# A change to a kernel

A Trainium2 kernel in Tile. Each change is traced through the code before it is run; then its result is given, and at the end why.

## The inputs

From the reference program:

~~~python
D_MODEL = 1024
BATCH = 1
SEQ = 512
DEPTH = 1
D_POOL = D_MODEL // 2
POOL_WINDOWS = (2, 4, 8, 16)
N_POOL_GROUPS = len(POOL_WINDOWS)
POOL_GROUP_DIM = D_POOL // N_POOL_GROUPS
V_HEAD_DIM = 64
N_HEADS = (D_MODEL // 2) // V_HEAD_DIM
D_ATTN = N_HEADS * V_HEAD_DIM
D_MIX = D_POOL + D_ATTN
QK_NOPE_DIM = 64
QK_ROPE_DIM = 32
QK_DIM = QK_NOPE_DIM + QK_ROPE_DIM
Q_LORA_RANK = D_MODEL // 4
KV_LORA_RANK = D_MODEL // 8
ROPE_THETA = 10000.0
Q_BLOCK = 128
D_IN_PROJ = D_POOL + Q_LORA_RANK + KV_LORA_RANK + QK_ROPE_DIM
N_EXPERTS = 32
TOP_K = 4
D_EXPERT = D_MODEL
SWIGLU_ALPHA = 1.702
SWIGLU_LIMIT = 7.0
MOE_BLOCK = 128
RMS_EPS = 1e-6
H_A = 4
DK_A = 128
DV_A = 128
W_A = H_A * DV_A
CONV_W = 4
CHUNK = 64
H_B = 4
R_KV = 128
DV_B = 128
W_B = H_B * DV_B
H_IDX = 8
D_IDX = 64
TOPK_MAX = 256
N_BUCKETS = 32
MAX_EXACT = 16
MAX_DIST = 128
EPS = 1e-6
SPLITS = (3 * W_A, W_A, H_A, H_A, H_B * R_KV, R_KV, W_B, H_IDX * D_IDX, D_IDX, H_IDX)
D_IN = 3792
def setup_inputs(seed=0):
    out = dict(first_inputs(seed))
    for name, value in second_inputs(seed + 1).items():
        if name != "x":
            out[name + "_2"] = value
    return out
def setup_inputs(seed=0):
    import zlib
    import numpy as np
    out = dict(_drawn_inputs(seed))
    spreads = {}
    factors = {'b_gate_up': 8.0,
     'b_down': 8.0,
     'b_ada_2': 4.433,
     'g_gdn_2': 14.35,
     'g_kv_2': 8.0,
     'rel_bias_2': 2.917,
     'g_post_2': 3.882}
    for name, (base, spread) in spreads.items():
        noise = np.random.default_rng([zlib.crc32(name.encode()), seed]).standard_normal(out[name].shape)
        drawn = base * np.exp(spread * noise) if base else spread * noise
        out[name] = __import__('jax').numpy.asarray(drawn.astype(out[name].dtype))
    for name, factor in factors.items():
        out[name] = (out[name] * factor).astype(out[name].dtype)
    return out
~~~

## The kernel

This version passes the check below. Parts that the changes do not touch are left out, as marked.

~~~python
import math
from contextlib import ExitStack
import ml_dtypes
import numpy as np
import concourse.bass as bass
import concourse.tile as tile
from concourse import mybir
F32 = mybir.dt.float32
BF = mybir.dt.bfloat16
I32 = mybir.dt.int32
F32R = mybir.dt.float32r
U32 = mybir.dt.uint32
AF = mybir.ActivationFunctionType
ALU = mybir.AluOpType
PSUM = bass.MemoryType.PSUM
# ... lines 16 to 49 left out
def _masks2():
# ... lines 51 to 54 left out
    for s in (1, 2, 4, 8, 16, 32):
        r.append((k // (2 * s) == m // (2 * s)) & (k // s % 2 == 1) & (m // s % 2 == 0))
# ... lines 57 to 89 left out
def layout(inputs):
# ... lines 91 to 130 left out
    wo2 = f("w_out_2")[0]
    parts = [small, *biq, bk[0], bk[1], bv[0], bv[1], bq[0], bq[1], *bqb, bk[2], bk[3], bv[2], bv[3], bq[2], bq[3],
             *bz, *bzb, wo2]
# ... lines 134 to 162 left out
def expert_plan():
# ... lines 164 to 166 left out
    while any(pools.values()):
# ... lines 168 to 171 left out
        order.append(pools[pick].pop(0))
        pe += pick - 2.7
    return order, caps
def build(tc, ia, out, dbg=None):
    nc = tc.nc
    ctx = ExitStack()
    V, A, G, T, S = nc.vector, nc.scalar, nc.gpsimd, nc.tensor, nc.sync
    mul, add, sub, mx, mn = ALU.mult, ALU.add, ALU.subtract, ALU.max, ALU.min
    def dump(name, src):
        if dbg is not None and name in dbg:
            S.dma_start(dbg[name], src)
    def bcast(ap, n=128):
        return bass.AP(tensor=ap.tensor, offset=ap.offset, ap=[[0, n], *list(ap.ap)[1:]])
    with ctx:
        cp = ctx.enter_context(tc.tile_pool(name="cp", bufs=1))
        wr = ctx.enter_context(tc.tile_pool(name="wr", bufs=2))
        xw = ctx.enter_context(tc.tile_pool(name="xw", bufs=2))
        vctx = ExitStack()
        mid = vctx.enter_context(tc.tile_pool(name="mid", bufs=1))
        vr = vctx.enter_context(tc.tile_pool(name="vr", bufs=3))
# ... lines 192 to 198 left out
        x3d = nc.dram_tensor("x3_rows", (512, 1024), F32).ap()
# ... lines 200 to 229 left out
        rings = {"w": wr, "x": xw, "v": vr, "u": ur, "z": zr}
# ... lines 231 to 234 left out
        def which(i, eng=S):
            if i < 2:
                return slice(i, i + 1)
# ... lines 238 to 257 left out
        def rows_of(i, turn, ng, cols, place, pool, bank, gates=None):
# ... lines 259 to 263 left out
            split = (slice(0, 2), slice(2, 6)) if gates else (slice(0, 6),)
# ... lines 265 to 300 left out
        w2t = {}
        def load_w2(c):
            w = wr.tile([128, 8, 512], F32, name="w2", tag="w")
# ... lines 304 to 309 left out
            w2t[c] = w
        with tc.tile_pool(name="t1", bufs=1) as tp, tc.tile_pool(name="ps1", bufs=1, space=PSUM) as ps:
            k4 = lambda name: tp.tile([128, 1024], F32, name=name, tag="k4", bufs=3)
            t2k = lambda name: tp.tile([128, 512], F32, name=name, tag="s2k", bufs=4)
            pmm = lambda name="pmm": ps.tile([128, 512], F32, name=name, tag="mm", bufs=3)
            ptp = lambda: ps.tile([128, 4, 128], F32, name="ptp", tag="tp", bufs=3)
            nh = _COLS["g_attn"][0] + 8
            S.dma_start(cpk[:, :nh], ia["cpk"][:, :nh])
            winb = wr.tile([128, 8, 416], F32, name="winb", tag="w")
            wina = wr.tile([128, 8, 512], F32, name="wina", tag="w")
            xb = xw.tile([128, 4096], F32, name="xb", tag="x")
            ws = xw.tile([128, 4096], F32, name="ws", tag="x")
# ... lines 322 to 327 left out
            posb = t2k("posb").bitcast(I32)
            S.dma_start(posb, bcast(ia["pos"]))
            post = tp.tile([128, 4], I32, name="post")
# ... lines 331 to 338 left out
            wrt = tp.tile([128, 8, 32], F32, name="wrt")
            S.dma_start(wrt, ia["w_router"])
            brt = tp.tile([128, 32], F32, name="brt")
# ... lines 342 to 345 left out
            sq = tp.tile([128, 1024], BF, name="sqj")
            ssq = tp.tile([128, 4], F32, name="ssq")
            rr = tp.tile([128, 4], F32, name="rr")
# ... lines 349 to 379 left out
            kr = tp.tile([128, 4, 32], F32, name="kr", tag="sa")
            kro = tp.tile([128, 4, 32], F32, name="kro", tag="sb")
            krt = tp.tile([128, 4, 16], F32, name="krt")
            krx = latb[:, 1536:2048].rearrange("p (t a b) -> p t a b", t=4, a=4)
            def latent(t):
# ... lines 385 to 387 left out
                ms = tp.tile([128, 2], F32, name="ms", bufs=2)
# ... lines 389 to 392 left out
                A.activation(kr[:, t], p[:, 384:416], AF.Copy)
                V.tensor_scalar(lat[t][:, :256], p[:, :256], ms[:, 0:1], None, op0=mul)
                V.tensor_scalar(lat[t][:, 256:], p[:, 256:384], ms[:, 1:2], None, op0=mul)
            def trans_lat(t):
# ... lines 397 to 399 left out
                sl = slice(128 * t, 128 * t + 128)
                A.activation(qnT[:, 0, sl], p[:, 0], AF.Copy, scale=C("g_q_a")[:, 0:1])
                A.activation(qnT[:, 1, sl], p[:, 1], AF.Copy, scale=C("g_q_a")[:, 1:2])
# ... lines 403 to 405 left out
            cs = kk
            cst = cs[:, 512:].rearrange("p (t i) -> p t i", t=4)
            snt = sn[:, 512:].rearrange("p (t i) -> p t i", t=4)
            tab = [ws[:, 3584:], scr[:, :512]]
            def rope_1():
                posf = tp.tile([128, 4], F32, name="posf")
# ... lines 412 to 418 left out
                V.tensor_scalar(kk, kk, MAGIC, None, op0=sub)
# ... lines 420 to 426 left out
                A.activation(cs, ang, AF.Sin, scale=0.5)
            def rope_2():
                V.tensor_tensor(cs, cs, cs, op=mul)
                V.tensor_scalar(cs, cs, -2.0, 1.0, op0=mul, op1=add)
                G.memset(tab[0][0:64], SCL)
                G.memset(tab[1][64:128], SCL)
                for i, o in ((0, 64), (1, 0)):
                    V.tensor_scalar(tab[i][o:o + 32], cs[o:o + 32, :512], SCL, None, op0=mul)
                    V.tensor_scalar(tab[i][o + 32:o + 64], sn[o + 32:o + 64, :512], C("sgncol")[o + 32:o + 64], SCL,
                                    op0=mul, op1=mul)
            def rope_k():
                V.tensor_tensor(kro[:, :, :16], kr[:, :, :16], cst, op=mul)
                V.tensor_tensor(krt, kr[:, :, 16:], snt, op=mul)
                V.tensor_tensor(kro[:, :, :16], kro[:, :, :16], krt, op=sub)
# ... lines 441 to 449 left out
            def bias_rows():
# ... lines 451 to 453 left out
                for hf in range(2):
                    p = pmm()
                    T.matmul(p[:4, :320], boh[:, 640:644], boh[:, 320 * hf:320 * hf + 320], start=True, stop=True)
                    A.activation(frs[:, 320 * hf:320 * hf + 320], p[:4, :320], AF.Copy)
# ... lines 458 to 463 left out
            def bias_flip(h):
                b = tbr.pop(h)
                for k in range(2):
                    p = pmm()
                    T.matmul(p, flip, b[:, k], start=True, stop=True)
                    A.activation(b[:, k], p, AF.Copy)
                S.dma_start(tbd[:, 1024 * h:1024 * h + 1024], b.rearrange("p h x -> p (h x)"))
            mix = [None]
            bps = tp.tile([128, 4], F32, name="bps")
            gsc = tp.tile([128, 4], F32, name="gsc")
            pst = ps.tile([128, 8], F32, name="pst", tag="sm", bufs=1)
            srcs = {}
            def feat(g):
# ... lines 477 to 480 left out
                A.activation(u[:, 16:], p, AF.Copy)
# ... lines 482 to 490 left out
            def diff(g):
                u = up[g]
                V.scalar_tensor_tensor(u[:, 16:], srcs[g][:, 16:], 2.0 ** -(g + 1), u[:, 16:], op0=mul, op1=sub)
            def pool(g):
                p = pmm()
                T.matmul(p, wpool[:, g], up[g][:, 16:], start=True, stop=True)
                q = t2k("sqp")
                A.activation(q, p, AF.Square, scale=C("pool_scale")[:, g:g + 1], bias=bps[:, g:g + 1])
                V.tensor_scalar(mix[0][:, g], p, C("b_pool")[:, g:g + 1], gsc[:, g:g + 1], op0=add, op1=mul)
# ... lines 500 to 504 left out
            sc = tp.tile([128, 8], F32, name="sc")
            adas = {}
            def load_ada(n):
                c, b = divmod(n, 3)
# ... lines 509 to 516 left out
            def mod_step():
                n = nmod[0]
                nmod[0] += 1
                c, b = divmod(n, 3)
# ... lines 521 to 527 left out
            def mod_sum():
# ... lines 529 to 535 left out
                for hf in range(2):
                    sl = slice(512 * hf, 512 * hf + 512)
# ... lines 538 to 542 left out
            def load_wout(i):
                w = wr.tile([128, 4, 1024], F32, name="wo", tag="w")
                S.dma_start(w, ia["w_out"][:, 4 * i:4 * i + 4])
                wout.append(w)
            def keys(i):
                p = pmm()
                T.matmul(p, wkv[:, 128 * i:128 * i + 128], kvT, start=True, stop=True)
                A.activation(KT[0:64, 2 * i], p[0:64], AF.Copy)
                A.activation(KT[64:128, 2 * i + 1], p[64:128], AF.Copy)
# ... lines 552 to 558 left out
            def value(t):
                p = pmm()
                T.matmul(p, kvT[:, 128 * t:128 * t + 128], wkv[:, 512:], start=True, stop=True)
                A.activation(vv[:, t], p, AF.Copy)
            norms, sct = {}, {}
            def scores(n):
                h, i = divmod(n, 4)
# ... lines 566 to 569 left out
                st = tp.tile([128, 4], F32, name="st", bufs=5)
                V.tensor_reduce(st[:, 0:1], p[:, :w], axis=mybir.AxisListType.X, op=mx, negate=True)
                return p, st, w
            def expo(n, p, st, w):
                e = t2k("pe")
# ... lines 575 to 581 left out
            def trans(n):
                h, i = divmod(n, 4)
# ... lines 584 to 587 left out
                A.activation(pts[:, h % 2, :i + 1, 128 * i:128 * i + 128], p[:, :i + 1], AF.Copy)
            def pv(pr):
# ... lines 590 to 594 left out
                A.activation(mix[0][:, 4 + pr], p, AF.Copy, scale=C("g_out_attn")[:, pr:pr + 1])
                q = t2k("sqa")
# ... lines 597 to 628 left out
            p4 = tp.tile([128, 1], F32, name="p4")
# ... lines 630 to 668 left out
            mix[0] = vr.tile([128, 8, 512], F32, name="mix", tag="v")
            LAG = 3
            between = {0: [lambda: value(2)], 1: [lambda: value(3)], 2: [lambda: keys(1)], 10: [lambda: keys(2)],
                       18: [lambda: keys(3)]}
            for h in range(2, 8):
                between.setdefault(4 * h - 5, []).append(lambda h=h: query(h))
# ... lines 675 to 677 left out
            for n in range(32 + LAG + 2):
# ... lines 679 to 684 left out
                if n >= LAG and (n - LAG) % 8 == 0 and n > LAG:
                    q = pv((n - LAG) // 8 - 1)
                    sums.append(lambda q=q: pv_sum(q))
                if n == 1:
                    diff(0)
                if n == LAG:
                    mods(24 - nmod[0])
                    mod_sum()
                if LAG <= n < 32 + LAG:
                    trans(n - LAG)
# ... lines 695 to 698 left out
                if n % 2 == 0 and n < 8:
                    q = pool(3 - n // 2)
                    sums.append(lambda g=3 - n // 2, q=q: pool_sum(g, q))
# ... lines 702 to 705 left out
                if n == 24:
                    x1b = xw.tile([128, 4096], F32, name="x1b", tag="x")
# ... lines 708 to 713 left out
            rp = tp.tile([128, 8], F32, name="rp")
            V.tensor_scalar(rp, pst, 1 / 512.0, EPS, op0=mul, op1=add)
            rpo = tp.tile([128, 8], F32, name="rpo")
            rstd(rpo[:, :4], rp[:, :4])
            rstd(rpo[:, 4:], rp[:, 4:])
            rr2 = tp.tile([128, 4], F32, name="rr2")
# ... lines 720 to 722 left out
            small4 = lambda name, n, dt=F32, tag=None: tp.tile([128, 4, n], dt, name=name, tag=tag or name)
# ... lines 724 to 727 left out
            tv = tp.tile([128, 4, 8], F32, name="tv")
            ntv = tp.tile([128, 4], F32, name="ntv")
            def out_part(t, part):
                pp = [pmm() for _ in range(2)]
                for c in range(4):
                    for hf in range(2):
                        T.matmul(pp[hf], mix[0][:, 4 * part + c, 128 * t:128 * t + 128], wout[part][:, c, 512 * hf:512 * hf + 512],
                                 start=c == 0, stop=c == 3)
                for hf in range(2):
                    o = x1[t][:, 512 * hf:512 * hf + 512]
                    V.scalar_tensor_tensor(o, pp[hf], rpo[:, 4 * part + t:4 * part + t + 1], o, op0=mul, op1=add)
# ... lines 739 to 749 left out
            def trans_x1(t):
                xTs[t] = k4("xT").rearrange("p (c s) -> p c s", c=8)
                for hf in range(2):
# ... lines 753 to 757 left out
                    else:
                        A.activation(xTs[t][:, 4 * hf:4 * hf + 4], p, AF.Copy)
# ... lines 760 to 798 left out
            gs = tp.tile([128, 4], F32, name="gs")
            gr = small4("gr", 1)
            def gates_0():
# ... lines 802 to 808 left out
                V.tensor_tensor(gr, gd[:, :, 0:1], R[:, :, 0:1, 2], op=sub)
                V.tensor_copy(R[:, :, 0:1, 3], gr)
                V.tensor_tensor(R[:, :, 0:1, 4], gr, R[:, :, 0:1, 3], op=sub)
            prep_a(0, tp, pmm, gates_0)
            V.scalar_tensor_tensor(key, pc[:32, :1], 32.0, C("kadd")[:32], op0=mul, op1=add)
            prep_r(0, pmm)
            dump("modT", modT)
            dump("gpost", gpost)
            dump("mix", mix[0])
            dump("lg", lg)
            dump("gd", gd)
            if dbg is not None and "hd" in dbg:
                S.dma_start(dbg["hd"], hdram[:512])
        with tc.tile_pool(name="mo", bufs=1) as mp, \
                tc.tile_pool(name="ps2", bufs=1, space=PSUM) as ps:
# ... lines 824 to 828 left out
            hgs.append(mp.tile([128, 1024], F32, name="hg1"))
            A.activation(hgs[1], C("pcol").to_broadcast([128, 1024]), AF.Copy, scale=0.0)
# ... lines 831 to 842 left out
            def slot(key):
                pieces[key].append(pieces[key].pop(0))
# ... lines 845 to 885 left out
            def act_t(a):
# ... lines 887 to 890 left out
                A.activation(aT, p, AF.Copy)
                return aT
            def down(i, g, aT, p, cs):
                st = ST[i]
                for c in cs:
# ... lines 896 to 900 left out
                if cs[-1] < 7:
# ... lines 902 to 910 left out
                st["scat"].append(d)
            def beyond():
# ... lines 913 to 921 left out
                V.tensor_tensor(cn, p[:, :32], C("caps"), op=sub)
                V.tensor_scalar(cn, cn, 0.0, 15.5, op0=mx, op1=add)
                V.tensor_scalar(un, cn, 1 / 32.0, MAGIC, op0=mul, op1=add)
                V.tensor_scalar(un, un, MAGIC, None, op0=sub)
# ... lines 926 to 931 left out
                V.tensor_tensor(un, ue, un, op=sub)
                V.tensor_copy(nu, ue[:1, 31:32])
                ep = mp.tile([128, 4, 32], F32, name="ep")
                V.tensor_tensor(EE, Rk, C("caps")[:, None, :].to_broadcast([128, 4, 32]), op=sub)
# ... lines 936 to 939 left out
            def places_1():
# ... lines 941 to 946 left out
                A.activation(gT, pg[:32].rearrange("p t s -> p (t s)"), AF.Copy)
# ... lines 948 to 964 left out
            def places_3():
# ... lines 966 to 974 left out
                V.tensor_tensor(gr, Gp, R[:, :, :, 2], op=sub)
                V.tensor_copy(R[:, :, :, 3], gr)
                V.tensor_tensor(R[:, :, :, 4], gr, R[:, :, :, 3], op=sub)
# ... lines 978 to 981 left out
            for i in range(NEXP):
# ... lines 983 to 1007 left out
                for n, (g, h) in enumerate(seq):
                    for kc in range(4 + 2 * h, 6 + 2 * h):
# ... lines 1010 to 1014 left out
                        if kc == 6 and g:
                            aTs.append(act_t(acts[g - 1]))
# ... lines 1017 to 1020 left out
                    if h:
                        acts.append(act(i, g, pg[g]))
                more(6 * i + 13)
                if i == 0:
# ... lines 1025 to 1028 left out
                    for h in range(2):
                        for g in range(ng):
                            if h == 0 and g == ng - 1:
                                aTs.append(act_t(acts[-1]))
                            down(i, g, aTs[g], ps_[g], range(4 * h, 4 * h + 4))
                        more(14 + h)
                else:
                    for g in range(ng):
                        last = g == ng - 2
                        down(i, g, aTs[g], p_ := bank("pdn")[:, :256], range(5))
                        if last:
                            aTs.append(act_t(acts[-1]))
# ... lines 1041 to 1045 left out
            with tc.For_i(0, nunits, 1):
# ... lines 1047 to 1060 left out
                V.tensor_tensor(gv, zs[:, :, 1], rv[:, :, 2], op=sub)
                V.tensor_copy(rv[:, :, 3], gv)
                V.tensor_tensor(rv[:, :, 4], gv, rv[:, :, 3], op=sub)
# ... lines 1064 to 1088 left out
            if dbg is not None and "yd" in dbg:
                S.dma_start(dbg["yd"], ydram[:2048])
                dump("perm", perm)
        vctx.close()
        with tc.tile_pool(name="t2", bufs=1) as tp, tc.tile_pool(name="ps3", bufs=1, space=PSUM) as ps:
            f32 = lambda name, shape, tag=None, bufs=1: tp.tile([128, *shape], F32, name=name, tag=tag or name, bufs=bufs)
# ... lines 1095 to 1100 left out
                def matmul(o, lhsT, rhs, **kw):
                    n = int(np.prod(rhs.shape[1:]))
                    clock[0] += max(0.1, n * (1 if rhs.dtype in (BF, F32R) else 4) / 2400.0)
                    return T.matmul(o, lhsT, rhs, **kw)
# ... lines 1105 to 1108 left out
            E = Tensor
            def weave(threads):
                live = [[g_, 0.0] for g_ in threads]
                while live:
                    best = None
                    for th_ in live:
                        r = th_[1]
                        if callable(r):
                            if not r():
                                continue
                            th_[1] = r = clock[0]
                        if r <= clock[0]:
                            best = th_
                            break
                        if best is None or r < best[1]:
                            best = th_
                    clock[0] = max(clock[0], best[1])
                    r = next(best[0], "end")
                    if r == "end":
                        live.remove(best)
                    else:
                        best[1] = r if callable(r) else clock[0] + (r or 0.0)
            junk_ = tp.tile([128, 512], BF, name="junk")
            junk = lambda: junk_
            junk2 = tp.tile([128, 1024], BF, name="junk2", tag="kT0")
            t2k = lambda name, shape=(512,): f32(name, list(shape), "k2", 5)
            d8 = lambda name, tag: f32(name, [2048], tag)
            xa = [d8("xa", "dA"), d8("xb", "dB")]
            xt = [xa[t // 2][:, 1024 * (t % 2):1024 * (t % 2) + 1024] for t in range(4)]
            gfin = w2t[0][:, :, 256:384]
# ... lines 1139 to 1143 left out
            cb2 = tp.tile([128, 1024], BF, name="cb2")
# ... lines 1145 to 1147 left out
            xnb = d8("xnb", "e0")
            h2h = tp.tile([128, 8, 512], F32R, name="h2h", tag="h2")
            wx8 = xw.tile([128, 4, 2, 4, 128], F32R, name="wx8", tag="x")
            h2l = xw.tile([128, 8, 512], F32R, name="h2l", tag="x")
            hfs = [f32("hfa", [8, 256], "kg"), f32("hfb", [8, 256], "attnT")]
# ... lines 1153 to 1155 left out
            xgs = [d8("xga", "uu"), d8("xgb", "wT")]
# ... lines 1157 to 1161 left out
            def keeps():
                for t in range(4):
                    yield 10.0
                    A.activation(xg[t], xg[t], AF.Copy, scale=ssq[:, t, 2:3])
                    S.dma_start(x3d[128 * t:128 * t + 128], xg[t])
# ... lines 1167 to 1181 left out
            def small(t):
                p = mm()
                for c in range(8):
                    T.matmul(p[:, :208], hf_[t][:, c], w2t[0][:, c, :208], start=c == 0, stop=c == 7)
                A.activation(sp[:, t], p[:, :208], AF.Copy)
            def parts(t):
                ts = slice(128 * t, 128 * t + 128)
                A.activation(h2h[:, :, ts], hf_[t], AF.Copy)
                V.tensor_tensor(h2l[:, :, ts], hf_[t], h2h[:, :, ts], op=sub)
# ... lines 1191 to 1208 left out
            def split(n):
                b, hf = divmod(n, 2)
                if n in wp or b >= 32:
                    return
                wv = w2t[b // 4][:, 4 * hf:4 * hf + 4, 128 * (b % 4):128 * (b % 4) + 128]
                hi, lo = pairs[n % 4] if b < 24 else pairs_z[n % 3]
                V.tensor_copy(hi, wv)
                V.tensor_tensor(lo, wv, hi, op=sub)
# ... lines 1217 to 1245 left out
            mc, ea, gh = mce[:, :4], mce[:, 4:8], mce[:, 8:9]
# ... lines 1247 to 1249 left out
            done = set()
            after = lambda *names: lambda: done.issuperset(names)
            def columns():
# ... lines 1253 to 1265 left out
                for t in range(4):
                    E.transpose(p[:, t], flat(ikd[:, t]), ident)
                V.tensor_copy(ikT, flat(p))
                done.add("ik")
# ... lines 1270 to 1283 left out
                V.tensor_tensor(sd, sy, sd, op=sub)
# ... lines 1285 to 1288 left out
                for t in range(4):
                    E.transpose(p[:, t], ck[:, t], ident)
# ... lines 1291 to 1299 left out
                E.matmul(p[:, 0, :16], K("U"), vec[:, 1], start=True, stop=True)
# ... lines 1301 to 1303 left out
                E.matmul(p[:, 0, :16], K("last"), vec[:, 2], start=True, stop=True)
                E.matmul(p[:, 0, 16:32], K("selE"), vec[:, 2], start=True, stop=True)
                E.matmul(p[:, 0, 32:48], K("selO"), vec[:, 2], start=True, stop=True)
# ... lines 1307 to 1310 left out
                done.add("vec")
                wz = [tp.tile([128, 4, 128], F32R, name=f"wz{i}", tag=("St", f"wz{i}")[i > 0]) for i in range(4)]
                wzs = tp.tile([128, 2, 4, 128], F32R, name="wzs", tag="sp")
                pairs_z.extend([(wz[0], wz[1]), (wz[2], wz[3]), (wzs[:, 0], wzs[:, 1])])
            kT, vT, sz = {}, {}, {}
            qg = f32("qg", [4, 512])
            kg = f32("kg", [4, 4, 128])
            aT = f32("attnT", [4, 4, 128])
            uu = f32("uu", [4, 4, 128])
            wT = f32("wT", [4, 512])
            rot = {}
            def project():
                def proj(b):
                    p = mm()
                    for c in range(8):
# ... lines 1326 to 1330 left out
                        E.matmul(p, lo[:, c % 4], h2h[:, c], start=c == 0, stop=False)
                        E.matmul(p, hi[:, c % 4], h2l[:, c], start=False, stop=False)
                        E.matmul(p, hi[:, c % 4], h2h[:, c], start=False, stop=c == 7)
# ... lines 1334 to 1340 left out
                def conv(b, dst, ch):
# ... lines 1342 to 1344 left out
                    c = t2k("cv")
                    A.activation(c, p, AF.Copy, scale=w[:, 3:4])
# ... lines 1347 to 1349 left out
                    def tail():
                        th = t2k("th")
                        A.activation(th, c, AF.Tanh, scale=0.5)
                        V.scalar_tensor_tensor(dst, th, 1.0, c, op0=add, op1=mul)
                    tails.append(tail)
# ... lines 1355 to 1357 left out
                rot["iq"] = f32("iqT", [4, 512], "e0")
                for b in range(4):
                    for p in proj(4 + b):
                        yield
                    A.activation(rot["iq"][:, b], p, AF.Copy)
                done.add("iq")
# ... lines 1364 to 1369 left out
                for h in range(2):
                    yield from conv(12 + h, qg[:, h], h)
                flush()
                done.add("heads0")
                yield after("index")
                rot["qb"] = f32("qb", [4, 512], "e0")
                for b in range(4):
# ... lines 1377 to 1380 left out
                    A.activation(rot["qb"][:, b], p, AF.Copy)
                yield after("free0")
# ... lines 1383 to 1387 left out
                for h in range(2, 4):
                    yield from conv(20 + h, qg[:, h], h)
                flush()
                done.add("heads1")
                load_w2(7)
                wx = xw.tile([128, 2, 4, 512], F32, name="wx", tag="x")
                for z in range(2):
                    sz[z] = wx[:, z]
                    for b in range(4):
                        for p in proj(24 + 4 * z + b):
                            yield
                        th = t2k("th")
                        A.activation(th, p, AF.Tanh, scale=0.5)
                        V.scalar_tensor_tensor(sz[z][:, b], th, 1.0, p, op0=add, op1=mul)
                    load_w2(8 + z)
            sc = {i: f32(f"sc{i}", [128 * (i + 1)]) for i in (1, 2, 3)}
            mb = {i: tp.tile([128, 128 * (i + 1)], BF, name=f"mb{i}") for i in (1, 2, 3)}
            def index_scores():
                yield after("iq", "ik")
                iqT = rot["iq"]
                for i in (1, 2, 3):
                    n = 128 * (i + 1)
                    for b in range(4):
                        pp = [q4(), q4()]
                        for r in range(2):
                            E.matmul(flat(pp[r])[:, :n], iqT[64 * r:64 * r + 64, b, 128 * i:128 * i + 128],
                                     ikT[64 * r:64 * r + 64, :n], start=True, stop=True)
                        for r in range(2):
                            h = 2 * b + r
                            tmp = t2k("rl")
                            A.activation(tmp[:, :n], flat(pp[r])[:, :n], AF.Relu, scale=iwa[:, i, h:h + 1])
# ... lines 1419 to 1424 left out
                    done.add(f"sc{i}")
                done.add("index")
            def topk():
                for i in (1, 2, 3):
                    yield after(f"sc{i}")
# ... lines 1430 to 1435 left out
            def delta(hf):
                yield after(f"heads{hf}", "vec")
                hs = (2 * hf, 2 * hf + 1)
                dA, dB, dC = d8("AB", "dA"), d8("TN", "dB"), f32("Z", [1024], "dC")
                v4 = lambda x: x.rearrange("p (a t n) -> p a t n", a=2, t=4)
                AA, Bm, Tm, Nm, Zm = v4(dA[:, :1024]), v4(dA[:, 1024:]), v4(dB[:, :1024]), v4(dB[:, 1024:]), v4(dC)
                wt = wT.rearrange("p h (t n) -> p h t n", t=4)
                kr, kb, vb = kg[:, 2 * hf:2 * hf + 2], wt[:, 2 * hf:2 * hf + 2], uu[:, 2 * hf:2 * hf + 2]
                ss = f32("ss", [2, 2, 4], "ss", 2)
                for a, h in enumerate(hs):
                    p = q4()
                    for t in range(4):
                        E.transpose(p[:, t], kT[h][:, 128 * t:128 * t + 128], ident)
# ... lines 1449 to 1452 left out
                for a, h in enumerate(hs):
                    p = q4()
                    for t in range(4):
                        E.transpose(p[:, t], vT[h][:, 128 * t:128 * t + 128], ident)
# ... lines 1457 to 1459 left out
                for a, h in enumerate(hs):
                    p = q4()
                    for t in range(4):
                        E.transpose(p[:, t], qg[:, h, 128 * t:128 * t + 128], ident)
# ... lines 1464 to 1467 left out
                s2 = slice(2 * hf, 2 * hf + 2)
# ... lines 1469 to 1471 left out
                V.tensor_tensor(th(RA), th(RK), th(GC), op=sub)
# ... lines 1473 to 1478 left out
                for a, h in enumerate(hs):
                    G.tensor_tensor(kb[:, a], kr[:, a], KB[:, :, h, None].to_broadcast([128, 4, 128]), op=mul)
                    G.tensor_tensor(kg[:, h], kr[:, a], KG[:, :, h, None].to_broadcast([128, 4, 128]), op=mul)
                yield 4.0
                for which in range(2):
                    for a, h in enumerate(hs):
                        p = q4()
                        row, cl, mk, rhs = ((RA, CA, mab, kT[h]), (RQ, RA, mqb, qg[:, h]))[which]
                        E.matmul(p, identb, mk[:, None, :].to_broadcast([128, 4, 128]), start=True, stop=False,
                                 skip_group_check=True)
                        for t in range(4):
                            E.matmul(p[:, t], row[:, t, h:h + 1].to_broadcast([128, 128]), ident, start=False, stop=True,
                                     skip_group_check=True)
                        dd = t2k("dd", (4, 128))
                        for t in range(4):
                            A.activation(dd[:, t], p[:, t], AF.Exp, bias=cl[:, t, h:h + 1])
                        p = q4()
                        for t in range(4):
                            E.matmul(p[:, t], kT[h][:, 128 * t:128 * t + 128], rhs[:, 128 * t:128 * t + 128],
                                     start=True, stop=True)
                        V.tensor_tensor((AA[:, a], aT[:, h])[which], p, dd, op=mul)
                        yield 0.5
                if hf == 0:
                    done.add("free0")
                a8 = lambda x: x.rearrange("p a t n -> p (a t) n")
                lev = lambda i: cb2[:, None, 256 + 128 * i:384 + 128 * i].to_broadcast([128, 8, 128])
                G.tensor_tensor(a8(Bm), a8(AA), lev(0), op=mul)
                V.tensor_tensor(a8(Tm), ident[:, None, :].to_broadcast([128, 8, 128]), a8(Bm), op=sub)
                for a, h in enumerate(hs):
                    p = q4()
                    for t in range(4):
                        E.transpose(p[:, t], RQ[:, t, h:h + 1].to_broadcast([128, 128]), ident)
                    dd = t2k("dd", (4, 128))
                    A.activation(dd, p, AF.Exp)
                    V.tensor_tensor(qg[:, h], qg[:, h], flat(dd), op=mul)
                    yield 1.5
                def tr():
                    for a in range(2):
                        p = q4()
                        for t in range(4):
                            E.transpose(p[:, t], Tm[:, a, t], ident)
                        A.activation(Nm[:, a], p, AF.Copy)
                tr()
                for l in range(1, 6):
                    G.tensor_tensor(a8(Bm), a8(AA), lev(l), op=mul)
                    yield 2.5 if l == 1 else 1.0
                    for a in range(2):
                        p = q4()
                        for t in range(4):
                            E.matmul(p[:, t], Bm[:, a, t], Nm[:, a, t], start=True, stop=True)
                        A.activation(Zm[:, a], p, AF.Copy)
                    yield 1.0
                    for a in range(2):
                        p = q4()
                        for t in range(4):
                            if l < 5:
                                E.matmul(p[:, t], Zm[:, a, t], Tm[:, a, t], start=True, stop=True)
                            else:
                                E.matmul(p[:, t], Tm[:, a, t], Zm[:, a, t], start=True, stop=True)
                        X = Tm if l < 5 else Nm
                        V.tensor_tensor(X[:, a], X[:, a], p, op=sub)
                    yield 1.2
                    if l < 5:
                        tr()
                for a, h in enumerate(hs):
                    p = q4()
                    for t in range(4):
                        E.matmul(p[:, t], Nm[:, a, t], vb[:, a, t], start=True, stop=True)
                    A.activation(uu[:, h], p, AF.Copy)
                    p = q4()
                    for t in range(4):
                        E.matmul(p[:, t], kb[:, a, t], Nm[:, a, t], start=True, stop=True)
                    A.activation(wT[:, h], flat(p), AF.Copy)
                    yield 0.5
            def deltas():
                yield from delta(0)
                yield from delta(1)
            weave([columns(), deltas(), index_scores(), topk(), keeps(), project()])
            wuv = f32("wuv", [4, 128], "ikT")
            S.dma_start(wuv, ia["w_uv"])
            TB = []
            for h in range(4):
# ... lines 1561 to 1569 stand in the diff
            dump("qg", qg)
# ... lines 1571 to 1577 stand in the diff
            def scan():
                St = f32("St", [4, 128])
                vns = [x.rearrange("p (h n) -> p h n", h=4) for x in (pta[:, 1536:], pe1k[:, 512:])]
                po = None
                for c in range(8):
                    t, r = c // 2, 64 * (c % 2)
                    rs = slice(r, r + 64)
                    cs_ = slice(64 * c, 64 * c + 64)
                    if r == 0:
                        if t > 1:
                            yield after(f"o{t - 2}")
                        po = ps.tile([128, 4, 128], F32, name="po", tag="po", bufs=2)
                    vn = uu[:, :, t]
                    if c:
                        vn = vns[c % 2]
                        pv = q4()
                        for h in range(4):
                            E.matmul(pv[rs, h], wT[:, h, cs_], St[:, h], start=True, stop=True)
                        V.tensor_tensor(vn[rs], uu[rs, :, t], pv[rs], op=sub)
                        for h in range(4):
                            E.matmul(po[rs, h], qg[:, h, cs_], St[:, h], start=h == 0, stop=False, skip_group_check=True)
                        yield 0.5
                    pS = q4() if c < 7 else None
                    if c < 7:
                        for h in range(4):
                            E.matmul(pS[:, h], kg[rs, h, t], vn[rs, h], start=True, stop=True)
                        for h in range(4):
                            if c:
                                V.scalar_tensor_tensor(St[:, h], St[:, h], gle[:, c % 2, t, h:h + 1], pS[:, h],
                                                       op0=mul, op1=add)
                            else:
                                V.tensor_copy(St[:, h], pS[:, h])
                    for h in range(4):
                        E.matmul(po[rs, h], aT[rs, h, t, r:r + 64], vn[rs, h], start=c == 0 and h == 0, stop=True,
                                 skip_group_check=True)
# ... lines 1613 to 1618 stand in the diff
                    yield after(f"po{t}")
                    po = outs[t]
                    mo_ = f32("mo", [4], "mo", 2)
                    for h in range(4):
                        A.activation(junk()[:, :128], po[:, h], AF.Square, scale=128 ** -0.5, accum_out=mo_[:, h:h + 1])
                    V.tensor_scalar(mo_, mo_, EPS, None, op0=add)
                    rstd(mo_, mo_)
                    yield 1.5
                    on = t2k("on", (4, 128))
                    V.tensor_tensor(on, po, mo_[:, :, None].to_broadcast([128, 4, 128]), op=mul)
                    done.add(f"o{t}")
                    yield 1.0
# ... lines 1631 to 1638 stand in the diff
                qb = rot["qb"]
                es = {}
                pe2 = f32("pe2", [1024], "dC")
                pes = [f32("pe0", [512], "sc3"), pe1k[:, :512],
                       pe2[:, :512], pe2[:, 512:]]
                def score(i, h):
                    n = 128 * (i + 1)
                    p = q4()
                    E.matmul(flat(p)[:, :n], qb[:, h, 128 * i:128 * i + 128], ckT[:, :n], start=True, stop=False)
                    E.matmul(flat(p)[:, :n], identb, mb[i] if i else cmaskb, start=False, stop=True)
                    e = pes[h]
                    st = f32("st", [4], "st", 4)
                    V.scalar_tensor_tensor(e[:, :n], flat(p)[:, :n], SCB, TB[h][:, 128 * (3 - i):], op0=mul, op1=add)
                    V.tensor_reduce(st[:, 0:1], e[:, :n], axis=mybir.AxisListType.X, op=mx, negate=True)
                    A.activation(e[:, :n], e[:, :n], AF.Exp, bias=st[:, 0:1], accum_out=st[:, 1:2])
                    es[i, h] = e, st, n
                def norm(i, h):
                    e, st, n = es[i, h]
                    V.reciprocal(st[:, 2:3], st[:, 1:2])
                    V.tensor_scalar(e[:, :n], e[:, :n], st[:, 2:3], None, op0=mul)
                pT = {}
                def trans(i, h):
                    e = es.pop((i, h))[0]
                    if h == 0:
                        pT[i] = (pta, ptb)[i % 2][:, :512 * (i + 1)].rearrange("p (j h n) -> p j h n", j=i + 1, h=4)
                    p = q4()
                    for j in range(i + 1):
                        E.transpose(p[:, j], e[:, 128 * j:128 * j + 128], ident)
                    A.activation(pT[i][:, :i + 1, h], p[:, :i + 1], AF.Copy)
                oTs = {}
                def gather(i):
                    p = flat(q4())
                    for j in range(i + 1):
                        E.matmul(p, ck[:, j], pT[i][:, j].rearrange("p h s -> p (h s)"), start=j == 0, stop=j == i)
                    oTs[i] = t2k("oT", (4, 128))
                    A.activation(flat(oTs[i]), p, AF.Copy)
                def lift(i):
                    p = q4()
                    oT = oTs.pop(i)
# ... lines 1678 to 1712 stand in the diff
                        A.activation(junk()[:, :512], pp[hf], AF.Square, scale=1 / 32.0,
                                     accum_out=m2[:, hf:hf + 1])
                    V.tensor_scalar(m1, m2[:, 0:1], m2[:, 1:2], EPS, op0=add, op1=add)
                    rstd(m1, m1)
                    for hf in range(2):
                        sl_ = slice(512 * hf, 512 * hf + 512)
                        y = t2k("y")
# ... lines 1720 to 1727 stand in the diff
        "b_gate_up", "w_down", "b_down", "g_final", "c_2", "w_ada_2", "b_ada_2", "g_pre_2", "w_in_2", "conv_w_2",
        "a_log_2", "dt_bias_2", "g_gdn_2", "g_kv_2", "w_uv_2", "rel_bias_2", "w_out_2", "g_post_2")
def kernel(**inputs):
    import concourse.bacc as bacc
    from concourse.bass_utils import run_bass_kernel_spmd
    nc = bacc.Bacc("TRN2", target_bir_lowering=False, num_devices=1)
    arrays = {f"in_{k}": v for k, v in layout({n: inputs[n] for n in _INS}).items()}
    ia = {k[3:]: nc.dram_tensor(k, v.shape, mybir.dt.from_np(v.dtype), kind="ExternalInput").ap()
          for k, v in arrays.items()}
    out = nc.dram_tensor("out", _OUT, F32, kind="ExternalOutput").ap()
    with tile.TileContext(nc) as tc:
        build(tc, ia, out)
    return run_bass_kernel_spmd(nc, [arrays], core_ids=[0]).results[0]["out"]
~~~

## The check

Each version is built for the chip and then run in the instruction-level simulator with its race detector on. The run must end, and the outputs must be finite and agree with the reference within bounds. A version can fail by a data race, a semaphore race, a deadlock, NaN or inf, wrong values, a read of memory that it has not written, or a refusal by the build. The simulator fills memory that was never written with NaN and refuses most reads of bytes that still belong to an earlier tile. Tile gives a tile its slot at its first write; tiles of one tag take their slots in the order in which the code first writes them, while other ready work may be reordered; a deadlock over slots is found when the kernel is built. The race detector takes semaphore waits and drains, with what follows from them, as order. Queue order serves between TensorE's matmuls and transposes, except in the row-tile case below; on another engine it does not order a compute instruction's write after an earlier compute instruction's read, whatever the distance. It also counts as data races, when nothing orders them, two engines on one PSUM bank and 32-partition quadrant, reads included; two matmuls from different row tiles of one tiling mode into one bank and quadrant; and two Pool instructions in which different Q7 cores both read or both write the same 16 partitions, the cores being counted from each operand's start partition. A wait on an engine's compute instruction covers its earlier compute instructions. Most reads of SBUF or PSUM bytes last written under another tensor's name are refused, padding included.

## Change 1, to the kernel above

~~~diff
--- before.py
+++ after.py
@@ -1561,9 +1561,7 @@
                 tb = f32("TB", [512], ("kT0", "kT1", "vT0", "vT1")[h])
                 S.dma_start(tb, tbd[:, 512 * h:512 * h + 512])
                 TB.append(tb)
-            xr = xw.tile([128, 4096], F32, name="xr", tag="x")
-            for t in range(4):
-                S.dma_start(xr[:, 1024 * t:1024 * t + 1024], x3d[128 * t:128 * t + 128])
+            mixl = xw.tile([128, 8, 512], F32R, name="mixl", tag="x")
             dump("uu", uu)
             dump("wT", wT)
             dump("kg", kg)
@@ -1571,7 +1569,11 @@
             dump("attnT", aT)
             for i in (1, 2, 3):
                 dump(f"sc{i}", sc[i])
-            mix = f32("mix", [8, 512], "h2")
+            mixh = tp.tile([128, 8, 512], F32R, name="mixh", tag="h2")
+            def mix_parts(m, cs, t):
+                ts = slice(128 * t, 128 * t + 128)
+                A.activation(mixh[:, cs, ts], m, AF.Copy)
+                V.tensor_tensor(mixl[:, cs, ts], m, mixh[:, cs, ts], op=sub)
             V.tensor_scalar(gh, K("g_gdn"), 0.5, None, op0=mul)
             outs = {}
             pta, ptb, pe1k = d8("pta", "dA"), d8("ptb", "dB"), f32("pe1", [1024], "sp")
@@ -1613,6 +1615,7 @@
                     if r:
                         outs[t] = po
                         done.add(f"po{t}")
+                    done.add(f"s{c}")
                     yield 0.6
             def scan_out():
                 for t in range(4):
@@ -1631,8 +1634,9 @@
                     p = q4()
                     for h in range(4):
                         E.transpose(p[:, h], on[:, h], ident)
-                    V.scalar_tensor_tensor(mix[:, 0:4, 128 * t:128 * t + 128], p, gh,
-                                           sz[0][:, :, 128 * t:128 * t + 128], op0=mul, op1=mul)
+                    m = t2k("mf", (4, 128))
+                    V.scalar_tensor_tensor(m, p, gh, sz[0][:, :, 128 * t:128 * t + 128], op0=mul, op1=mul)
+                    mix_parts(m, slice(0, 4), t)
                     done.add(f"a{t}")
             SCB = 128.0 ** -0.5
             def sparse():
@@ -1678,35 +1682,61 @@
                     for h in range(4):
                         E.matmul(p[:, h], wuv[:, h], oT[:, h], start=True, stop=True)
                     sl_ = slice(128 * i, 128 * i + 128)
-                    V.scalar_tensor_tensor(mix[:, 4:8, sl_], p, 0.5, sz[1][:, :, sl_], op0=mul, op1=mul)
+                    m = t2k("mf", (4, 128))
+                    V.scalar_tensor_tensor(m, p, 0.5, sz[1][:, :, sl_], op0=mul, op1=mul)
+                    mix_parts(m, slice(4, 8), t)
                     done.add(f"b{i}")
                 units = [(i, h) for i in range(4) for h in range(4)]
                 LAG = 3
                 for n in range(len(units) + LAG + 2):
                     if n < len(units):
                         score(*units[n])
+                    if n == len(units) - 1:
+                        done.add("q3")
                     if 1 <= n <= len(units):
                         norm(*units[n - 1])
                     if n >= LAG and n - LAG < len(units):
                         trans(*units[n - LAG])
                     if n >= LAG + 1 and units[min(n - LAG - 1, 15)][1] == 3 and n - LAG - 1 < 16:
                         gather(units[n - LAG - 1][0])
+                        done.add(f"g{units[n - LAG - 1][0]}")
                     if n >= LAG + 2 and units[min(n - LAG - 2, 15)][1] == 3 and n - LAG - 2 < 16:
                         lift(units[n - LAG - 2][0])
                     yield 0.3
+            wo = {}
+            xr = []
+            def halves():
+                for k, (tag, needs) in enumerate((("kg", "s6"), ("dA", "g2"), ("e0", "q3"), ("wT", "s7"), ("qg", "s7"),
+                                                  ("uu", "s7"), ("attnT", "s7"), ("dB", "g3"))):
+                    yield after("s6", needs)
+                    q, hf = divmod(k, 2)
+                    w = tp.tile([128, 2, 2, 512], F32R, name="wo2", tag=tag)
+                    wv = w2t[8 + hf][:, 2 * q:2 * q + 2]
+                    A.activation(w[:, 0], wv, AF.Copy)
+                    V.tensor_tensor(w[:, 1], wv, w[:, 0], op=sub)
+                    wo[q, hf] = w
+                    done.add(f"w{q}{hf}")
+                xr.append(wr.tile([128, 4096], F32, name="xr", tag="w"))
+                for t in range(4):
+                    S.dma_start(xr[0][:, 1024 * t:1024 * t + 1024], x3d[128 * t:128 * t + 128])
             def output():
                 for t in range(4):
                     yield after(f"a{t}", f"b{t}")
-                    x = xr[:, 1024 * t:1024 * t + 1024]
                     if t % 2:
                         pp = [flat(ps.tile([128, 4, 128], F32, name="po", tag="po", bufs=2)) for _ in range(2)]
                     else:
                         pp = [mm(), mm()]
+                    ts = slice(128 * t, 128 * t + 128)
                     for c in range(8):
-                        for hf in range(2):
-                            E.matmul(pp[hf], mix[:, c, 128 * t:128 * t + 128], w2t[8 + hf][:, c], start=c == 0, stop=c == 7)
+                        if t == 0 and c % 2 == 0:
+                            yield after(f"w{c // 2}0", f"w{c // 2}1")
+                        for k, (a, j) in enumerate(((mixl, 0), (mixh, 1), (mixh, 0))):
+                            for hf in range(2):
+                                E.matmul(pp[hf], a[:, c, ts], wo[c // 2, hf][:, j, c % 2], start=c == 0 and k == 0,
+                                         stop=c == 7 and k == 2)
                         if c < 7:
                             yield 0.0
+                    x = xr[0][:, 1024 * t:1024 * t + 1024]
                     m2 = f32("m2", [2], "m2", 2)
                     m1 = f32("m1", [1], "m1", 2)
                     for hf in range(2):
@@ -1720,8 +1750,7 @@
                         V.scalar_tensor_tensor(y, pp[hf], m1, gpost[:, sl_], op0=mul, op1=mul)
                         V.tensor_tensor(x[:, sl_], y, x[:, sl_], op=add)
                         (S, A)[hf].dma_start(out[0, 128 * t:128 * t + 128, sl_], x[:, sl_])
-            weave([scan(), scan_out(), sparse(), output()])
-            dump("mix2", mix)
+            weave([scan(), scan_out(), sparse(), halves(), output()])
 _OUT = (1, 512, 1024)
 _INS = ("x", "positions", "g_attn_norm", "w_in", "w_pool", "b_pool", "pool_scale", "g_q_a", "w_q_b", "g_kv_a",
         "w_kv_b", "g_out_pool", "g_out_attn", "w_out", "g_ffn_norm", "w_router", "b_router", "w_gate_up",
~~~

### Trace

1. The hunks, in order.
 - `xr` leaves pool `xw` tag "x"; `mixl` ([128,8,512] F32R, 16 KiB) takes its place there.
 - `mix` (tag "h2") becomes `mixh` (F32R, same tag); `mix_parts` writes high and low parts.
 - `scan` adds flags `s0`..`s7`.
 - `scan_out` writes a "k2" tile `m`, then `mix_parts` for chunks 0:4.
 - `lift` does the same for chunks 4:8; `sparse` adds flags `q3` and `g0`..`g3`.
 - `halves` is new: eight `wo2` tiles in tags kg, dA, e0, wT, qg, uu, attnT, dB, then `xr` in `wr` tag "w", loaded by four DMAs from `x3d`.
 - `output` issues three F32R matmuls per chunk and half in place of one F32 matmul, with waits on the `w` flags at t=0.
 - The weave gains `halves()`; the `mix2` dump goes.

2. Slot sizes. A `wo2` tile is 2·2·512·4 = 8192 bytes per partition. `kg` is 4·4·128·4 = 8192, `wT`, `qg`, `uu` and `attnT` are 2048 floats = 8192, and dA, dB, e0 come from `d8` (2048 floats) = 8192. `mixl` is 16384, equal to `wx` and to the removed `xr`. `xr` in "w" is 16384, equal to `w2`'s 8·512·4. No tag grows.

3. Slot "x". The last four tiles are `wx8`, `h2l`, `wx`, then `mixl`, with two slots. `wx` still holds `sz`. `h2l` is last read by `E.matmul(p, hi[:, c % 4], h2l[:, c], ...)` in `proj(31)`. Is that emitted before `mixl`'s first write? The first `weave` has returned before any `mix_parts` runs, so `mixl` receives `h2l`'s slot with ordinary release waits. `mixh` in "h2" likewise follows `h2h`, whose last readers are in that same weave.

4. Does each `wo2` come after the last use of its tag's earlier tile, as the code is emitted? A later-emitted access to the old tile could close a cycle.
 - kg: read in `E.matmul(pS[:, h], kg[rs, h, t], ...)` only for `c < 7`. The flag `s6` is added after trip c=6, so the last read is emitted.
 - dA: `pta` serves `vns[0]` (columns 1536:) and even `pT`. `vns[c % 2]` is slot 0 for c=2,4,6; the reads at c=6 precede `s6`. `pT[2]` uses 512·3 = 1536 columns and is last read by `gather(2)`, followed by `g2`. For dA the loop demands both `s6` and `g2`.
 - e0: `qb` is read in `score`. The last is units[15], at n=15, and `q3` is added at `n == len(units) - 1` = 15, right after.
 - wT, qg, uu, attnT: at c=7 `pv` reads wT, the subtraction reads uu, the `po` products read qg and aT. `s7` follows all of them.
 - dB: `ptb` holds `pT[1]` and `pT[3]`; `gather(3)` at n=19 precedes `g3`.
 All eight close.

5. Slot "w". After `project`, `w2t[8]` and `w2t[9]` hold the two slots. `halves` reads `w2t[8 + hf][:, 2 * q:2 * q + 2]` for k=0..7; k=6 is the last reader of `w2t[8]`, k=7 of `w2t[9]`. `xr` is first written after k=7. `output` no longer reads `w2t`. So no read of `w2t` is left behind `xr`. Is `xr[0]` present when `output` indexes it? `done.add("w31")` and `xr.append(...)` lie in one step with no yield between, and `output` at t=0 must pass `after("w30", "w31")` first. The list is filled.

6. `mix_parts` and operand legality. `m` is [128,4,128] F32 in SBUF, written by VectorE from one PSUM input `p` and SBUF `sz`; the Trainium skill's PSUM page allows at most one PSUM tensor input, and there is one. ScalarE writes `mixh[:, cs, ts]`, then VectorE writes `m - mixh`. Every SBUF operand starts at partition 0, so no two inputs start in different quadrants. The matmul operands `mixl`, `mixh` and `wo2` were all produced as F32R, both sides of each product agree, and the outputs are 512 fp32 columns, one bank.

7. Coverage and values. For c=5: q=2, `wo[2, hf][:, j, 1]` is row block 2·2+1 = 5 of `w2t[8+hf]`. c=0 gives block 0, c=7 gives `wo[3, hf][:, j, 1]` = block 7. j=0 is the high part, j=1 the low part. The products are low·high, high·low, high·high; only low·low is missing, which is second order. `start` holds only at c=0,k=0 and `stop` only at c=7,k=2, per half in its own bank. Scale is unchanged. Columns `ts` for t=0..3 of chunks 0:4 come before flag `a{t}` and of chunks 4:8 before `b{t}`, and `output` waits on both.

8. Could the weave stall? `halves` waits on flags in the order s6, g2, q3, s7, s7, s7, s7, g3. `scan` waits only on `o{t-2}`, `scan_out` only on `po{t}`, `sparse` only on time. None waits on `halves` or `output`, so no cycle exists, and while a callable is unmet some timed thread or satisfied flag remains. `output` waits on `halves` alone for its `w` flags.

9. Slots of "po" and "k2" with `output` at t=1. Its `pp` takes both "po" slots, which need the readers of po(2) and po(3) in `scan_out`. The t=1 matmuls come after t=0's c=7, hence after `s7`, so all of scan's `po` writes are already emitted. One question: could a `y` tile of t=1 precede `on` of t=3 in tag "k2", so that `y` needs `pp`, `pp` needs po(3) released, and that needs `on`? From `s7` to `y` of t=1 there are c=2..7 of t=0 (36 matmuls) and 48 matmuls of t=1, each 512/2400 = 0.21, about 18 units of clock. `scan_out` stands before `output` in the list and needs 1.5 units after `po3` to emit `on`, a little more if it is still on t=2. `on` is therefore emitted first.

10. Live "k2" tiles across yields are at most one `on` and one `oT`; `mf` is consumed within its step, as `y` appears to be. Five buffers hold that. Holding t=0's two `mm` banks over the `w` waits blocks nothing that `halves` needs from PSUM, since `halves` uses none; the remaining `q4` definitions are left out.

11. Ordering of new accesses. `xr`'s four DMAs read `x3d`, written by `keeps` in the first weave; the same DRAM tensor and rows were read earlier in the removed lines, and now are read later. The DMA into the reused "w" slot waits on the ScalarE and VectorE readers through the tile release, and `x` is read after the load under its own name. The output DMAs read `x[:, sl_]` after the VectorE add.

12. Weighing. The riskiest new access is the write of `wo2` into tags still used by the scan and attention; the flags `s6`, `s7`, `g2`, `g3`, `q3` each come after the last emitted reader. The second is `xr` in "w", closed by its place after k=7. No fault was reached; the left-out lines (`mm`, `q4`, the unseen uses of names) keep some doubt. The forecast is that it passes.

Verdict before the run: it passes the check (chance of passing: 83 in 100).

### Result

The version read memory that it had not written, or went out of bounds.

~~~text
RuntimeError: Attempt to read data for sbuf tensor mixl_13286 (id: 910) accessed memory that's potentially conflicting with
  - h2l_11054 (line 1151, 
~~~

## Trying a fix

The message says that a read of `mixl` (mixl_13286, id 910) met bytes last written as `h2l` (h2l_11054, line 1151); its text is cut there. Both use tag "x", so `mixl` likely sits in `h2l`'s slot. `lift(i)` computes columns `sl_` from `i`, but the added `mix_parts(m, slice(4, 8), t)` passes `t`, which `lift` and `sparse` do not bind. It is the leftover `t` of `build`, likely 3, so all four calls write one 128-column block of chunks 4:8. Flags `b0` to `b3` still rise, and `output` reads the unwritten blocks, likely first at t=0, c=4. `mixh` has the same gap over `h2h`. Each call must pass its own block, `i`. The call in `scan_out` and the loops in `halves` and `output` bind their own `t`.

~~~diff
--- before.py
+++ after.py
@@ -1685,5 +1685,5 @@
                     m = t2k("mf", (4, 128))
                     V.scalar_tensor_tensor(m, p, 0.5, sz[1][:, :, sl_], op0=mul, op1=mul)
-                    mix_parts(m, slice(4, 8), t)
+                    mix_parts(m, slice(4, 8), i)
                     done.add(f"b{i}")
                 units = [(i, h) for i in range(4) for h in range(4)]
~~~

With `i`, the four calls of `lift` fill chunks 4:8 of both tiles in blocks 0 to 3, each before its `b` flag, and `scan_out` fills chunks 0:4. Thus 8 chunks by 4 blocks are written before their reads. The patch changes no tile, size or emission order, so slots stay as built. What remains is a hidden fault later in `output`, such as a race at the reused tags or at `xr`; none is visible. Chance of passing: 90 in 100.

The patched version passed the check.

The run confirms the corrected index: the check passes with that one argument changed, though the patched version was not run on a chip. The patch cures the fault, adds no ordering and gives up nothing of the change. The line of `build` that leaves `t` bound after the change is among those left out, so the leftover value 3 and the place of the first failing read remain inferences, marked "likely"; that the four calls share one block does not depend on that value. No other printed call of `mix_parts` needs mending.

## Why change 1 failed

The check's rule decides the case: most reads of bytes last written under another tensor's name are refused, and this read, by a matmul, was. A raised flag such as `b0` shows only that its line of code was reached, not which columns were written before it.

Before the change, `lift` wrote `mix[:, 4:8, sl_]`, and `sl_` was computed from `i`, so each block was filled under its own index. By the code a chip would be harmed: leftover `h2l` and `h2h` values would enter the output sums. Not run.

The trace in hindsight. Step 7 went wrong: "Columns `ts` for t=0..3 of chunks 0:4 come before flag `a{t}` and of chunks 4:8 before `b{t}`". It took the flag's index for the written columns' index. Step 1 had already blurred this with "`lift` does the same for chunks 4:8", and step 6 checked `m` and the body of `mix_parts` without the index that each of the two calls passes.

The printed lines decide it. In `lift(i)` the line `sl_ = slice(128 * i, 128 * i + 128)` uses `i`, while the new call three lines on passes `t`. Running `lift(0)` and `lift(1)` by hand gives one column block for both, whatever value `t` holds.

Step 12 ranked the `wo2` tags riskiest and so passed over the coverage of `mixl`, although step 3 had placed it in `h2l`'s slot. The size and flag counts of steps 2 and 4 hold on recount.

To carry over. When a write inside nested functions is moved into a shared helper, resolve every argument in the scope of each call site, and list which columns each call writes against those the reader takes.
